# A change to a kernel

A Trainium2 kernel in raw Bass. Each change is traced through the code before it is run; then its result is given, and at the end why.

## The inputs

From the reference program:

~~~python
D_MODEL = 1024
BATCH = 1
SEQ = 1024
DEPTH = 1
CHUNK = 64
MIX_WIDTH = D_MODEL
CONV_WIDTH = MIX_WIDTH // 2
POOL_WIDTH = MIX_WIDTH - CONV_WIDTH
CONV_HEADS = 8
CONV_K = 3
POOL_WINDOWS = (2, 4, 8, 16)
POOL_GROUPS = len(POOL_WINDOWS)
POOL_GROUP_WIDTH = POOL_WIDTH // POOL_GROUPS
IN_PROJ_WIDTH = 3 * CONV_WIDTH + POOL_WIDTH
D_FF = 4 * D_MODEL
EPS = 1e-6
kernel_name = "hybrid_shortconv_multipool_block"
_drawn_inputs = setup_inputs
def setup_inputs(seed: int = 0) -> dict:
    key = jax.random.key(seed)
    ks = jax.random.split(key, 12)
    f32 = jnp.float32
    x = jax.random.normal(ks[0], (BATCH, SEQ, D_MODEL), f32)
    norm_mix_g = 1.0 + 0.05 * jax.random.normal(ks[1], (DEPTH, D_MODEL), f32)
    w_in = jax.random.normal(ks[2], (DEPTH, D_MODEL, IN_PROJ_WIDTH), f32) * D_MODEL ** -0.5
    conv_w = jax.random.normal(ks[3], (DEPTH, CONV_K, CONV_WIDTH), f32) * CONV_K ** -0.5
    pool_w = jax.random.normal(ks[4], (DEPTH, POOL_GROUPS, POOL_GROUP_WIDTH, POOL_GROUP_WIDTH), f32) * POOL_GROUP_WIDTH ** -0.5
    pool_scale = 1.0 + 0.1 * jax.random.normal(ks[5], (DEPTH, POOL_WIDTH), f32)
    w_out = jax.random.normal(ks[6], (DEPTH, MIX_WIDTH, D_MODEL), f32) * MIX_WIDTH ** -0.5
    norm_mlp_g = 1.0 + 0.05 * jax.random.normal(ks[7], (DEPTH, D_MODEL), f32)
    w_ff1 = jax.random.normal(ks[8], (DEPTH, D_MODEL, D_FF), f32) * D_MODEL ** -0.5
    w_ff2 = jax.random.normal(ks[9], (DEPTH, D_FF, D_MODEL), f32) * D_FF ** -0.5
    norm_final_g = 1.0 + 0.05 * jax.random.normal(ks[10], (D_MODEL,), f32)
    return {"x": x, "norm_mix_g": norm_mix_g, "w_in": w_in, "conv_w": conv_w,
            "pool_w": pool_w, "pool_scale": pool_scale, "w_out": w_out,
            "norm_mlp_g": norm_mlp_g, "w_ff1": w_ff1, "w_ff2": w_ff2,
            "norm_final_g": norm_final_g}
def setup_inputs(seed=0):
    import zlib
    import numpy as np
    out = dict(_drawn_inputs(seed))
    spreads = {}
    factors = {}
    for name, (base, spread) in spreads.items():
        noise = np.random.default_rng([zlib.crc32(name.encode()), seed]).standard_normal(out[name].shape)
        drawn = base * np.exp(spread * noise) if base else spread * noise
        out[name] = __import__('jax').numpy.asarray(drawn.astype(out[name].dtype))
    for name, factor in factors.items():
        out[name] = (out[name] * factor).astype(out[name].dtype)
    return out
~~~

## The kernel

This version passes the check below. Parts that the changes do not touch are left out, as marked.

~~~python
from contextlib import ExitStack
import concourse.bass as bass
from concourse import mybir
P = 128
T = 1024
D = 1024
HALF = 512
TILES = T // P
DB = D // P
KC = 4
D_FF = 4 * D
CHUNKS = D_FF // (KC * P)
CONV = 512
WINDOWS = (2, 4, 8, 16)
TAPS = 3
EPS = 1e-6
PAD = 16
STAGES = 4
UP_SLOTS = 2
MIX_UNITS = [("v", 0), ("v", 1), ("v", 2), ("v", 3), ("h", 0), ("pw", 0), ("c", 0), ("b", 0),
             ("h", 1), ("c", 1), ("b", 1), ("h", 2), ("c", 2), ("b", 2), ("h", 3), ("c", 3), ("b", 3)]
MIX_COLUMN = {"h": 0, "b": CONV, "c": 2 * CONV, "v": 3 * CONV}
MIX_LOADS = [("v", 0), ("v", 1), ("v", 2), ("out", 4), ("v", 3), ("out", 5), ("h", 0), ("out", 6),
# ... lines 24 to 26 left out
CHUNK_LOADS = [("ff1", 0), ("ff1", 1), ("ff2", 0), ("ff1", 2), ("ff2", 1), ("ff1", 3), ("ff2", 2), ("ff2", 3)]
N_MIX_LOADS = len(MIX_LOADS)
N_CHUNK_LOADS = len(CHUNK_LOADS)
assert N_CHUNK_LOADS % STAGES == 0
UP_BANKS, DOWN_BANKS = 2, 4
G_PAIR = 0
G_PW = 4
G_POOL = G_PW + 8
G_CONV = G_POOL + 16
G_MLP = G_CONV + 16
UP_ORDER = [u for u in MIX_UNITS if u not in (("v", 0), ("v", 1), ("pw", 0))]
S_MLP = 2 * len(UP_ORDER)
ORDER_FIRST = [(0, 0), (1, 0), (0, 1), (1, 1), (2, 0), (2, 1), (3, 0), (3, 1)]
ORDER_LATER = [(j, h) for j in range(KC) for h in range(2)]
LAST_OF_UNIT = {order_id: {j: max(i for i, (u, _) in enumerate(order) if u == j) for j in range(KC)}
                for order_id, order in (("first", ORDER_FIRST), ("later", ORDER_LATER))}
A_MLP = 16
N_CONV_BLOCKS = CONV // P
ROW_TAPS, ROW_SCALE, ROW_GAIN, N_ROWS = 0, 12, 16, 24
ROWS_BANK = 5
WARM_BANK = 4
WARM = (2, 0, 0, 0, 4)
def up_group(unit, half):
    return 2 * UP_ORDER.index(unit) + half
def load_number(c, pos):
    return N_MIX_LOADS + N_CHUNK_LOADS * c + pos
def build(nc, x, norm_mix_g, w_in, conv_w, pool_w, pool_scale, w_out, norm_mlp_g, w_ff1, w_ff2,
          norm_final_g, out):
    F32, F32R = mybir.dt.float32, mybir.dt.float32r
    ACT, ALU = mybir.ActivationFunctionType, mybir.AluOpType
# ... lines 57 to 60 left out
    with ExitStack() as ctx:
        def sb(name, shape, dt=F32):
            return ctx.enter_context(nc.sbuf_tensor(name, shape, dt))
        def sem(name):
            return ctx.enter_context(nc.semaphore(name))
# ... lines 66 to 71 left out
        down_lo = sb("down_lo", [P, KC, D], F32R)
        up_hi = sb("up_hi", [P, UP_SLOTS, D], F32R)
        up_lo = sb("up_lo", [P, UP_SLOTS, D], F32R)
        raw = sb("raw", [P, STAGES, D])
        scratch = sb("scratch", [P, 3, PAD + T])
# ... lines 77 to 79 left out
        rows = sb("rows", [N_ROWS, P])
        cols = sb("cols", [P, N_ROWS])
        ones = sb("ones", [P, P])
        warm = sb("warm", [P, HALF])
        rstd_row = sb("rstd_row", [P, T])
        sumsq = sb("sumsq", [P, 2, 3 * TILES])
        half_mean = sb("half_mean", [P, 3 * TILES])
        meansq = sb("meansq", [P, 3 * TILES])
        root = sb("root", [P, 3 * TILES])
        guess = sb("guess", [P, 3 * TILES])
        newton = sb("newton", [P, 2, 3 * TILES])
        rstd = sb("rstd", [P, 3 * TILES])
        psum = [ctx.enter_context(nc.psum_tensor(f"bank{b}", [P, HALF], F32)) for b in range(8)]
        row = [scratch[:, i, PAD:PAD + T] for i in range(3)]
        gain = row[2]
        diagonal = row[2].rearrange("p (m t) -> p m t", t=P)
        x_landed = [sem(f"x_landed{m}") for m in range(TILES)]
        raw_landed = [sem(f"raw_landed{s}") for s in range(STAGES)]
        gain_landed, rows_landed, stored = sem("gain_landed"), sem("rows_landed"), sem("stored")
        ident_zeroed, ident_ready, consts_ready = sem("ident_zeroed"), sem("ident_ready"), sem("consts_ready")
        cols_transposed, cols_ready = sem("cols_transposed"), sem("cols_ready")
        ones_ready, w_gained = sem("ones_ready"), sem("w_gained")
        diagonal_ready, rstd_spread, rstd_row_ready = sem("diagonal_ready"), sem("rstd_spread"), sem("rstd_row_ready")
        squared, mean_ready, root_ready = sem("squared"), sem("mean_ready"), sem("root_ready")
        table_loaded = sem("table_loaded")
        squared_late = sem("squared_late")
        half_mean_ready, h_ready = sem("half_mean_ready"), sem("h_ready")
        newton_step, rstd_ready, normed = sem("newton_step"), sem("rstd_ready"), sem("normed")
        transposed, xt_hi_ready, xt_ready = sem("transposed"), sem("xt_hi_ready"), sem("xt_ready")
        w_hi_ready, w_ready = sem("w_hi_ready"), sem("w_ready")
        up_done, down_done = sem("up_done"), sem("down_done")
        bank_read = [sem(f"bank_read{b}") for b in range(UP_BANKS + DOWN_BANKS)]
        window_added, head_ready, pooled = sem("window_added"), sem("head_ready"), sem("pooled")
        u_hi_ready, u_ready = sem("u_hi_ready"), sem("u_ready")
        tap_done, y_ready = sem("tap_done"), sem("y_ready")
        squared_relu = sem("squared_relu")
        act_hi_ready, act_ready = sem("act_hi_ready"), sem("act_ready")
        def up_bank(s):
            return s % UP_BANKS
        def down_bank(g):
            return UP_BANKS + g % DOWN_BANKS
        def transpose_bank(norm, m, q):
            return (6, 7, 0, 1)[(2 * m + q) % 4] if norm == 0 else 6 + q
        def wait_group(eng, kind, base, step, c=0):
            eng.wait_ge(up_done if kind == "up" else down_done, base + 1 + step * c)
        def wait_bank_read(eng, kind, base, step, c=0):
            if kind == "up":
                i = base // UP_BANKS
                unit = UP_ORDER[i] if base < S_MLP else None
                gates = sum(u[0] == "b" for u in UP_ORDER[:i])
                if unit and unit[0] == "b":
                    eng.wait_ge(y_ready, 2 * unit[1] + base % 2 + 1)
                else:
                    eng.wait_ge(bank_read[up_bank(base)], i - gates + 1 + step // UP_BANKS * c)
            elif G_PW <= base < G_POOL:
                eng.wait_ge(act_ready, base - G_PW + 1)
            else:
                maps = 2 if base >= G_POOL else 0
                eng.wait_ge(bank_read[down_bank(base)], base // DOWN_BANKS - maps + 1 + step // DOWN_BANKS * c)
        def wait_unit(eng, unit):
            if unit == ("pw", 0):
                wait_group(eng, "down", G_PW + 7, 0)
            elif unit in UP_ORDER:
                wait_group(eng, "up", up_group(unit, 1), 0)
            else:
                wait_group(eng, "down", G_PAIR + 2 + unit[1], 0)
        def split_target(what, c, u=None):
            kind, j = what
            if kind in ("out", "ff2"):
                return down_hi[:, j % KC, :], down_lo[:, j % KC, :], D
            if kind == "ff1":
                slot = (len(MIX_UNITS) + j) % UP_SLOTS
            else:
                slot = MIX_UNITS.index(what) % UP_SLOTS
            width = KC * P if kind == "pw" else D
            return up_hi[:, slot, 0:width], up_lo[:, slot, 0:width], width
        block = ctx.enter_context(nc.Block())
        @block.sync
        def _(sp):
            def load(n0, per_chunk, what, c):
                kind, j = what
                slot = n0 % STAGES
                if n0 >= STAGES:
                    sp.wait_ge(w_ready, n0 - STAGES + 1 + per_chunk * c)
                dst = raw[:, slot, :]
                if kind == "out":
                    src = w_out[0, j * P:(j + 1) * P, :]
                elif kind == "ff2":
                    src = w_ff2[0, bass.ds(c * (KC * P) + j * P, P), :]
                elif kind == "ff1":
                    dst = dst.rearrange("p (k e) -> p k e", e=P)
                    src = w_ff1_cols[:, :, bass.ds(c * (KC * P) + j * P, P)]
                elif kind == "pw":
                    dst = dst[:, 0:KC * P].rearrange("p (g e) -> p g e", e=P)
                    src = pool_w[0].rearrange("g c e -> c g e")
                else:
                    e0 = MIX_COLUMN[kind] + j * P
                    dst = dst.rearrange("p (k e) -> p k e", e=P)
                    src = w_in_cols[:, :, e0:e0 + P]
                sp.dma_start(dst, src).then_inc(raw_landed[slot], 16)
            def load_gain(g):
                sp.dma_start(gain, g.partition_broadcast(P)).then_inc(gain_landed, 16)
            def load_tile(m):
                sp.dma_start(stream[:, m, :], x_tiles[m]).then_inc(x_landed[m], 16)
# ... lines 184 to 211 left out
        def _(pool):
# ... lines 213 to 216 left out
            nc.gpsimd.affine_select(out=ident[:, :], in_=ident[:, :], compare_op=ALU.not_equal, fill=1.0,
                                    base=0, pattern=[[-1, P]], channel_multiplier=1).then_inc(ident_ready, 1)
            nc.gpsimd.memset(scratch[:, :, 0:PAD], 0.0).then_inc(consts_ready, 1)
            for t in range(WINDOWS[-1]):
                nc.gpsimd.memset(counts[:, t:t + 1], 1.0 / (t + 1)).then_inc(consts_ready, 1)
            pool.wait_ge(cols_ready, 1)
            for n, (kind, _) in enumerate(MIX_LOADS):
                if kind in MIX_COLUMN:
                    pool.wait_ge(raw_landed[n % STAGES], 16 * (n // STAGES + 1))
                    block_k = raw[:, n % STAGES, :].rearrange("p (k e) -> p k e", e=P)
# ... lines 227 to 229 left out
        N_CONSTS = 1 + WINDOWS[-1]
        @block.scalar
        def _(act):
            def split_hi(what, n0, per_chunk=0, c=0):
                hi, _, width = split_target(what, c)
                if what[0] in MIX_COLUMN:
                    act.wait_ge(w_gained, sum(kind in MIX_COLUMN for kind, _ in MIX_LOADS[:n0]) + 1)
                else:
                    act.wait_ge(raw_landed[n0 % STAGES], 16 * (n0 // STAGES + 1) + 16 * (per_chunk // STAGES) * c)
                nc.scalar.activation(hi, raw[:, n0 % STAGES, 0:width], ACT.Copy).then_inc(w_hi_ready, 1)
            def split_mix_hi(what):
                n = MIX_LOADS.index(what)
                if what[0] != "out":
                    u = MIX_UNITS.index(what)
                    if u >= UP_SLOTS:
                        wait_unit(act, MIX_UNITS[u - UP_SLOTS])
                elif what[1] < KC:
                    wait_group(act, "down", G_CONV - 1, 0)
                split_hi(what, n)
            def root_of_mean(q, at):
                act.wait_ge(mean_ready, q + 1)
                nc.scalar.activation(root[:, at], meansq[:, at], ACT.Sqrt).then_inc(root_ready, 1)
            def root_mean_square(norm, m):
                i = norm * TILES + m
                base = G_CONV if norm == 1 else G_MLP + 16 * (CHUNKS - 1)
                for half in range(2):
                    part = slice(half * HALF, (half + 1) * HALF)
                    wait_bank_read(act, "down", base + 2 * m + half, 0)
                    if norm == 1 and m >= 2:
                        act.wait_ge(transposed, 2 * TILES + 2 * (m - 1))
                    nc.scalar.activation(row[m % 2][:, part], stream[:, m, part], ACT.Square,
                                         accum_out=sumsq[:, half, i:i + 1]).then_inc(squared, 1)
                root_of_mean(i - TILES + 1, slice(i, i + 1))
            def transpose_hi(norm, m):
                for q in range(2):
                    n = 2 * (norm * TILES + m) + q
                    act.wait_ge(transposed, n + 1)
                    nc.scalar.activation(xt_hi[:, 4 * q:4 * q + 4, m * P:(m + 1) * P],
                                         psum[transpose_bank(norm, m, q)][:, :].rearrange(
                                             "p (k t) -> p k t", t=P),
                                         ACT.Copy).then_inc(xt_hi_ready, 1)
            def sum_of_squares(m):
                act.wait_ge(x_landed[m], 16)
                if m >= 2:
                    act.wait_ge(squared, m - 1)
                nc.scalar.activation(row[m % 2], stream[:, m, :], ACT.Square,
                                     accum_out=sumsq[:, 0, m:m + 1]).then_inc(squared, 1)
            act.wait_ge(ones_ready, 1)
            nc.scalar.activation(root[:, 0:1], ones[:, 0:1], ACT.Sqrt).then_inc(table_loaded, 1)
            act.dma_start(rows[ROW_GAIN:ROW_GAIN + DB, :],
                          norm_mix_g[0].rearrange("(k p) -> k p", p=P)).then_inc(rows_landed, 16)
            act.dma_start(rows[ROW_TAPS:ROW_TAPS + 12, :],
                          conv_w[0].rearrange("t (j p) -> (t j) p", p=P)).then_inc(rows_landed, 16)
            act.dma_start(rows[ROW_SCALE:ROW_SCALE + 4, :],
                          pool_scale[0].rearrange("(j p) -> j p", p=P)).then_inc(rows_landed, 16)
            transpose_hi(0, 0)
            act.wait_ge(cols_transposed, 1)
            nc.scalar.activation(cols[:, :], psum[ROWS_BANK][:, 0:N_ROWS], ACT.Copy).then_inc(cols_ready, 1)
            transpose_hi(0, 1)
            split_mix_hi(("v", 0))
            transpose_hi(0, 2)
            transpose_hi(0, 3)
            for m in range(4):
                sum_of_squares(m)
            transpose_hi(0, 4)
            split_mix_hi(("v", 1))
            act.wait_ge(table_loaded, 1)
            root_of_mean(0, slice(0, TILES))
            for m in range(5, TILES):
                transpose_hi(0, m)
            for half in range(2):
                act.wait_ge(rstd_spread, half + 1)
                nc.scalar.activation(rstd_row[:, half * HALF:(half + 1) * HALF], psum[6 + half][:, :],
                                     ACT.Copy).then_inc(rstd_row_ready, 1)
            split_mix_hi(("v", 2))
            for j in range(KC):
                if j >= 1:
                    split_mix_hi([("v", 3), ("h", 0), ("pw", 0)][j - 1])
                split_mix_hi(("out", KC + j))
                act.wait_ge(pooled, j + 1)
                nc.scalar.activation(act_hi[:, j, :], row[1 + j % 2], ACT.Copy).then_inc(u_hi_ready, 1)
            for j in range(N_CONV_BLOCKS):
                if j == 0:
                    split_mix_hi(("c", 0))
                    for i in range(8):
                        g = G_PW + i
                        wait_group(act, "down", g, 0)
                        nc.scalar.activation(act_hi[:, i // 2, (i % 2) * HALF:(i % 2 + 1) * HALF],
                                             psum[down_bank(g)][:, :], ACT.Copy,
                                             scale=cols[:, ROW_SCALE + i // 2:ROW_SCALE + i // 2 + 1]).then_inc(act_hi_ready, 1)
                split_mix_hi(("b", j))
                if j < 3:
                    split_mix_hi(("h", j + 1))
                    if j >= 1:
                        split_mix_hi(("out", 2 * j - 1))
                else:
                    wait_unit(act, ("c", 3))
                    split_hi(CHUNK_LOADS[0], load_number(0, 0))
                for half in range(2):
                    act.wait_ge(y_ready, 2 * j + half + 1)
                    nc.scalar.activation(act_hi[:, j, half * HALF:(half + 1) * HALF],
                                         row[0][:, half * HALF:(half + 1) * HALF],
                                         ACT.Copy).then_inc(act_hi_ready, 1)
                if j < 3:
                    split_mix_hi(("c", j + 1))
                    if j < 2:
                        split_mix_hi(("out", 2 * j))
                else:
                    wait_unit(act, ("b", 3))
                    split_hi(CHUNK_LOADS[1], load_number(0, 1))
            for m in range(TILES):
                root_mean_square(1, m)
                if m >= 2:
                    transpose_hi(1, m - 2)
            def relu(order, c, i):
                k, half = order[i]
                act.wait_ge(squared_relu, i - 1 + 8 * c) if not (isinstance(c, int) and c == 0 and i < 2) else None
                wait_group(act, "up", S_MLP + i, 8, c)
                r = row[0][:, (i % 2) * HALF:(i % 2 + 1) * HALF]
                nc.scalar.activation(r, psum[up_bank(i)][:, :], ACT.Relu).then_inc(bank_read[up_bank(i)], 1)
                wait_bank_read(act, "up", S_MLP + i, 8, c)
                nc.scalar.activation(act_hi[:, k, half * HALF:(half + 1) * HALF], r,
                                     ACT.Square).then_inc(act_hi_ready, 1)
            def split_ff1(j, c, order_id):
                wait_group(act, "up", S_MLP + LAST_OF_UNIT[order_id][j - 2], 8, c)
                pos = CHUNK_LOADS.index(("ff1", j))
                split_hi(("ff1", j), load_number(0, pos), N_CHUNK_LOADS, c)
            def split_ff2(k, c):
                pos = CHUNK_LOADS.index(("ff2", k))
                split_hi(("ff2", k), load_number(0, pos), N_CHUNK_LOADS, c)
            def split_next_ff1(c):
                for j in range(2):
                    wait_group(act, "up", S_MLP + LAST_OF_UNIT["later"][2 + j], 8, c)
                    split_hi(("ff1", j), load_number(1, j), N_CHUNK_LOADS, c)
            transpose_hi(1, TILES - 2)
            transpose_hi(1, TILES - 1)
            wait_group(act, "down", G_MLP - 1, 0)
            relu(ORDER_FIRST, 0, 0)
            split_ff2(0, 0)
            relu(ORDER_FIRST, 0, 1)
            relu(ORDER_FIRST, 0, 2)
            split_ff1(2, 0, "first")
            relu(ORDER_FIRST, 0, 3)
            split_ff2(1, 0)
            split_ff1(3, 0, "first")
            relu(ORDER_FIRST, 0, 4)
            split_ff2(2, 0)
            split_ff2(3, 0)
            for i in range(5, 8):
                relu(ORDER_FIRST, 0, i)
            split_next_ff1(0)
            def chunk(c):
                wait_group(act, "down", G_MLP - 1, 16, c)
                for j in range(KC):
                    if j in (1, 2):
                        split_ff1(j + 1, c, "later")
                    if j == 0:
                        split_ff2(0, c)
                    elif j < 3:
                        split_ff2(j, c)
                    else:
                        split_ff2(3, c)
                    relu(ORDER_LATER, c, 2 * j)
# ... lines 393 to 400 left out
        def _(dve):
            def split_lo(what, n0, per_chunk=0, c=0):
                hi, lo, width = split_target(what, c)
                dve.wait_ge(w_hi_ready, n0 + 1 + per_chunk * c)
                nc.vector.tensor_tensor(lo, raw[:, n0 % STAGES, 0:width], hi.bitcast(F32),
                                        ALU.subtract).then_inc(w_ready, 1)
            def split_mix_lo(what):
                split_lo(what, MIX_LOADS.index(what))
            def reciprocal_root(q, at):
                dve.wait_ge(root_ready, q + 1)
# ... lines 411 to 424 left out
            def normalise(norm, m):
# ... lines 426 to 438 left out
                if norm == 1:
                    nc.vector.scalar_tensor_tensor(row[m % 2], stream[:, m, :], rstd[:, at], gain,
                                                   ALU.mult, ALU.mult).then_inc(normed, 1)
                else:
                    for half in range(2):
                        part = slice(half * HALF, (half + 1) * HALF)
                        nc.vector.scalar_tensor_tensor(stream[:, m, part], stream[:, m, part], rstd[:, at],
                                                       gain[:, part], ALU.mult, ALU.mult).then_inc(normed, 1)
            def transpose_lo(norm, m):
                for q in range(2):
                    n = 2 * (norm * TILES + m) + q
                    hi = xt_hi[:, 4 * q:4 * q + 4, m * P:(m + 1) * P]
                    dve.wait_ge(xt_hi_ready, n + 1)
                    nc.vector.tensor_tensor(xt_lo[:, 4 * q:4 * q + 4, m * P:(m + 1) * P],
                                            psum[transpose_bank(norm, m, q)][:, :].rearrange(
                                                "p (k t) -> p k t", t=P),
                                            hi.bitcast(F32), ALU.subtract).then_inc(xt_ready, 1)
            def add_group(base, i, c=0, first=False):
                g = base + i
                dst = stream[:, i // 2, (i % 2) * HALF:(i % 2 + 1) * HALF]
                if not first:
                    wait_bank_read(dve, "down", g - 16, 16, c)
                wait_group(dve, "down", g, 16, c)
                nc.vector.tensor_tensor(dst, psum[down_bank(g)][:, :], dst,
                                        ALU.add).then_inc(bank_read[down_bank(g)], 1)
            transpose_lo(0, 0)
            transpose_lo(0, 1)
            transpose_lo(0, 2)
            split_mix_lo(("v", 0))
            transpose_lo(0, 3)
            for m in range(4, TILES):
                dve.wait_ge(x_landed[m], 16)
                if m >= 5:
                    dve.wait_ge(squared_late, m - 4)
                nc.vector.tensor_tensor_reduce(out=row[2], in0=stream[:, m, :], in1=stream[:, m, :],
                                               scale=1.0, scalar=0.0, op0=ALU.mult, op1=ALU.add,
                                               accum_out=sumsq[:, 0, m:m + 1]).then_inc(squared_late, 1)
                if m == 5:
                    transpose_lo(0, 4)
                    split_mix_lo(("v", 1))
            dve.wait_ge(squared, 4)
            dve.wait_ge(squared_late, 4)
            nc.vector.tensor_scalar(meansq[:, 0:TILES], sumsq[:, 0, 0:TILES], 1.0 / D, EPS, ALU.mult,
                                    ALU.add).then_inc(mean_ready, 1)
            reciprocal_root(0, slice(0, TILES))
            dve.wait_ge(ident_ready, 1)
            for m in range(TILES):
                nc.vector.tensor_scalar(diagonal[:, m, :], ident[:, :], rstd[:, m:m + 1], None,
                                        ALU.mult).then_inc(diagonal_ready, 1)
            for m in range(5, TILES):
                transpose_lo(0, m)
            def from_psum(row_part, psum_part, rstd_part, done):
                nc.vector.tensor_tensor(row_part, psum_part, rstd_part, ALU.mult).then_inc(done, 1)
            split_mix_lo(("v", 2))
            dve.wait_ge(consts_ready, N_CONSTS)
            dve.wait_ge(rstd_row_ready, 2)
            added = 0
            for j in range(KC):
                w = WINDOWS[j]
                for half in range(2):
                    part = slice(half * HALF, (half + 1) * HALF)
                    kind, g = ("down", G_PAIR + 2 * half + j) if j < 2 else ("up", up_group(("v", j), half))
                    bank = down_bank(g) if j < 2 else up_bank(g)
                    wait_group(dve, kind, g, 0)
                    if j >= 1:
                        dve.wait_ge(pooled, j)
                    from_psum(row[0][:, part], psum[bank][:, :], rstd_row[:, part], bank_read[bank])
                for half in range(2):
                    if j < 2:
                        wait_bank_read(dve, "down", G_PAIR + 2 * half + j, 0)
                    else:
                        wait_bank_read(dve, "up", up_group(("v", j), half), 0)
                if j >= 1:
                    dve.wait_ge(u_ready, j)
                src = 0
                for i in range(j + 1):
                    dst = 1 + i % 2
                    shift = 1 << i
                    nc.vector.tensor_tensor(row[dst], scratch[:, src, PAD:PAD + T],
                                            scratch[:, src, PAD - shift:PAD + T - shift],
                                            ALU.add).then_inc(window_added, 1)
# ... lines 520 to 538 left out
            for j in range(N_CONV_BLOCKS):
                for half in range(2):
                    part = slice(half * HALF, (half + 1) * HALF)
                    s = up_group(("h", j), half)
                    if j == 0:
                        dve.wait_ge(pooled, KC)
                    else:
                        dve.wait_ge(act_ready, 8 + 2 * j)
                    wait_group(dve, "up", s, 0)
                    from_psum(row[0][:, part], psum[up_bank(s)][:, :], rstd_row[:, part],
                              bank_read[up_bank(s)])
                for half in range(2):
                    part = slice(half * HALF, (half + 1) * HALF)
                    wait_bank_read(dve, "up", up_group(("h", j), half), 0)
                    nc.vector.tensor_tensor(row[0][:, part], row[0][:, part], rstd_row[:, part],
                                            ALU.mult).then_inc(h_ready, 1)
                if j == 0:
                    split_mix_lo(("c", 0))
                    for i in range(8):
                        g, part = G_PW + i, slice((i % 2) * HALF, (i % 2 + 1) * HALF)
                        dve.wait_ge(act_hi_ready, i + 1)
                        nc.vector.scalar_tensor_tensor(act_lo[:, i // 2, part], psum[down_bank(g)][:, :],
                                                       cols[:, ROW_SCALE + i // 2:ROW_SCALE + i // 2 + 1],
                                                       act_hi[:, i // 2, part].bitcast(F32),
                                                       ALU.mult, ALU.subtract).then_inc(act_ready, 1)
                split_mix_lo(("b", j))
                for half in range(2):
                    part = slice(half * HALF, (half + 1) * HALF)
                    s = up_group(("c", j), half)
                    dve.wait_ge(h_ready, 2 * j + half + 1)
                    if half == 0 and j >= 1:
                        dve.wait_ge(tap_done, 8 * j)
                    wait_group(dve, "up", s, 0)
                    nc.vector.tensor_tensor(row[1][:, part], psum[up_bank(s)][:, :], row[0][:, part],
                                            ALU.mult).then_inc(bank_read[up_bank(s)], 1)
                if j == 0:
                    for i in range(16):
                        add_group(G_POOL, i, first=True)
                if j < 3:
                    split_mix_lo(("h", j + 1))
                    if j >= 1:
                        split_mix_lo(("out", 2 * j - 1))
                else:
                    split_lo(CHUNK_LOADS[0], load_number(0, 0))
                for half in range(2):
                    part = slice(half * HALF, (half + 1) * HALF)
                    wait_bank_read(dve, "up", up_group(("c", j), half), 0)
                    for tap in range(TAPS):
                        lag = TAPS - 1 - tap
                        z = scratch[:, 1, PAD + half * HALF - lag:PAD + (half + 1) * HALF - lag]
                        weight = cols[:, ROW_TAPS + 4 * tap + j:ROW_TAPS + 4 * tap + j + 1]
                        if tap == 0:
                            nc.vector.tensor_scalar(row[0][:, part], z, weight, None,
                                                    ALU.mult).then_inc(tap_done, 1)
                        else:
                            nc.vector.scalar_tensor_tensor(row[0][:, part], z, weight, row[0][:, part],
                                                           ALU.mult, ALU.add).then_inc(tap_done, 1)
# ... lines 596 to 598 left out
                for half in range(2):
                    part = slice(half * HALF, (half + 1) * HALF)
                    s = up_group(("b", j), half)
                    dve.wait_ge(tap_done, 8 * j + 4 * half + 4)
                    wait_group(dve, "up", s, 0)
                    nc.vector.tensor_tensor(row[0][:, part], psum[up_bank(s)][:, :], row[0][:, part],
                                            ALU.mult).then_inc(y_ready, 1)
                    dve.wait_ge(y_ready, 2 * j + half + 1)
# ... lines 607 to 622 left out
            def square(order, c, i):
                k, half = order[i]
                part = slice(half * HALF, (half + 1) * HALF)
                side = slice((i % 2) * HALF, (i % 2 + 1) * HALF)
                wait_bank_read(dve, "up", S_MLP + i, 8, c)
                if not (isinstance(c, int) and c == 0 and i < 2):
                    dve.wait_ge(act_ready, A_MLP - 1 + i + 8 * c)
                nc.vector.tensor_tensor(row[1][:, side], row[0][:, side], row[0][:, side],
# ... lines 631 to 635 left out
            def split_chunk_lo(what, c):
                split_lo(what, load_number(0, CHUNK_LOADS.index(what)), N_CHUNK_LOADS, c)
            transpose_lo(1, TILES - 2)
            transpose_lo(1, TILES - 1)
# ... lines 640 to 652 left out
            def down(c):
                for i in range(16):
                    add_group(G_MLP, i, c)
                    if i in (2, 4):
                        j = i // 2 - 1
                        split_lo(("ff1", j), load_number(1, j), N_CHUNK_LOADS, c)
            def chunk(c):
                for j in range(KC):
                    if j in (1, 2):
                        split_chunk_lo(("ff1", j + 1), c)
                    split_chunk_lo(("ff2", j), c)
                    square(ORDER_LATER, c, 2 * j)
                    square(ORDER_LATER, c, 2 * j + 1)
# ... lines 666 to 668 left out
                down(c)
            chunk(CHUNKS - 1)
            for m in range(TILES):
                add_group(G_MLP, 2 * m, CHUNKS - 1)
                add_group(G_MLP, 2 * m + 1, CHUNKS - 1)
                normalise(2, m)
        @block.tensor
        def _(pe):
            def products(dst, stationary, moving, first, last):
                (s_hi, s_lo), (m_hi, m_lo) = stationary, moving
                nc.tensor.matmul(dst, s_hi, m_hi, start=first, stop=False)
                nc.tensor.matmul(dst, s_hi, m_lo, start=False, stop=False)
                return nc.tensor.matmul(dst, s_lo, m_hi, start=False, stop=last)
            def transpose_tile(norm, m):
                if norm == 0:
                    pe.wait_ge(x_landed[m], 16)
                else:
                    pe.wait_ge(normed, m + 1)
                for q in range(2):
                    n = 2 * (norm * TILES + m) + q
                    reuse = 4 if norm == 0 else 2
                    if n >= reuse:
                        pe.wait_ge(xt_ready, n - reuse + 1)
                    for k in range(4):
                        at = (4 * q + k) * P
                        src = stream[:, m, at:at + P] if norm == 0 else row[m % 2][:, at:at + P]
                        last = nc.tensor.transpose(psum[transpose_bank(norm, m, q)][:, k * P:(k + 1) * P],
                                                   src, ident[:, :])
                    last.then_inc(transposed, 1)
            def wait_bank_free(kind, base, step=0, c=0):
                banks = UP_BANKS if kind == "up" else DOWN_BANKS
                if base >= banks:
                    wait_bank_read(pe, kind, base - banks, step, c)
            def up_product(slot, half, bank, done, between={}):
                for k in range(DB):
                    if k in between:
                        between[k]()
                    cols_k = slice(k * P, (k + 1) * P)
                    part = slice(half * HALF, (half + 1) * HALF)
                    last = products(psum[bank][:, :],
                                    (up_hi[:, slot, cols_k], up_lo[:, slot, cols_k]),
                                    (xt_hi[:, k, part], xt_lo[:, k, part]), k == 0, k == DB - 1)
                last.then_inc(done, 1)
            def mix_up(unit, half):
                s = up_group(unit, half)
                if half == 0:
                    pe.wait_ge(w_ready, MIX_LOADS.index(unit) + 1)
                wait_bank_free("up", s)
                up_product(MIX_UNITS.index(unit) % UP_SLOTS, half, up_bank(s), up_done)
            def down_product(base, i, c, weight_load, act_base, positions):
                g, m, n = base + i, i // 2, i % 2
                wait_bank_free("down", g, 16, c)
                for k in range(KC):
                    if i == 0:
                        load0, per_chunk = weight_load(k)
                        pe.wait_ge(w_ready, load0 + 1 + per_chunk * c)
                    if i in (0, TILES):
                        pe.wait_ge(act_ready, act_base + positions[(k, i // TILES)] + 1 + 8 * c)
                    last = products(psum[down_bank(g)][:, :],
                                    (act_hi[:, k, m * P:(m + 1) * P], act_lo[:, k, m * P:(m + 1) * P]),
                                    (down_hi[:, k, n * HALF:(n + 1) * HALF],
                                     down_lo[:, k, n * HALF:(n + 1) * HALF]), k == 0, k == KC - 1)
                last.then_inc(down_done, 1)
            later = {kh: i for i, kh in enumerate(ORDER_LATER)}
            early = {kh: i for i, kh in enumerate(ORDER_FIRST)}
            def transpose_rows():
                pe.wait_ge(rows_landed, 48)
                nc.tensor.transpose(psum[ROWS_BANK][:, 0:N_ROWS], rows[:, :],
                                    ident[0:N_ROWS, 0:N_ROWS]).then_inc(cols_transposed, 1)
            def warm_up(n):
                for _ in range(n):
                    nc.tensor.matmul(psum[WARM_BANK][:, :], ones[:, :], warm[:, :], start=True, stop=True)
            pe.wait_ge(ones_ready, 2)
            warm_up(WARM[0])
            pe.wait_ge(ident_ready, 1)
            def pair(j, half, between={}):
                if half == 0:
                    pe.wait_ge(w_ready, MIX_LOADS.index(("v", j)) + 1)
                pe.wait_ge(xt_ready, 8 * (half + 1))
                up_product(j, half, down_bank(G_PAIR + 2 * half + j), down_done, between)
            def spread_rstd():
                pe.wait_ge(ones_ready, 1)
                pe.wait_ge(xt_ready, 2 * TILES)
                pe.wait_ge(diagonal_ready, TILES)
                for m in range(TILES):
                    last = nc.tensor.matmul(psum[6 + m // 4][:, (m % 4) * P:(m % 4 + 1) * P], ones[:, :],
                                            diagonal[:, m, :], start=True, stop=True)
                    if m % 4 == 3:
                        last.then_inc(rstd_spread, 1)
# ... lines 758 to 765 left out
            pair(0, 1, {4: spread_rstd})
            pe.wait_ge(cols_ready, 1)
            pair(1, 1)
            for unit in MIX_UNITS[2:5]:
                for half in range(2):
                    mix_up(unit, half)
            def pooling_maps(i0):
                slot = MIX_UNITS.index(("pw", 0)) % UP_SLOTS
                for i in range(i0, i0 + 4):
                    g, j, part = G_PW + i, i // 2, slice((i % 2) * HALF, (i % 2 + 1) * HALF)
                    wait_bank_free("down", g)
                    pe.wait_ge(u_ready, j + 1)
                    products(psum[down_bank(g)][:, :],
                             (up_hi[:, slot, j * P:(j + 1) * P], up_lo[:, slot, j * P:(j + 1) * P]),
                             (act_hi[:, j, part], act_lo[:, j, part]), True, True).then_inc(down_done, 1)
            pe.wait_ge(w_ready, MIX_LOADS.index(("pw", 0)) + 1)
            pooling_maps(0)
            mix_up(("c", 0), 0)
            pooling_maps(4)
            mix_up(("c", 0), 1)
            for i in range(16):
                down_product(G_POOL, i, 0, lambda k: (MIX_LOADS.index(("out", KC + k)), 0), 0, later)
            for unit in MIX_UNITS[7:]:
                for half in range(2):
                    mix_up(unit, half)
            for m in range(TILES):
                for n in range(2):
                    down_product(G_CONV, 2 * m + n, 0, lambda k: (MIX_LOADS.index(("out", k)), 0), 8, later)
                if m >= 2:
                    transpose_tile(1, m - 2)
            def mlp_up(order, i, c, between={}):
                j, half = order[i]
                if (j, 0) == order[i]:
                    pos = CHUNK_LOADS.index(("ff1", j))
                    pe.wait_ge(w_ready, load_number(0, pos) + 1 + N_CHUNK_LOADS * c)
                wait_bank_free("up", S_MLP + i, 8, c)
                up_product((len(MIX_UNITS) + j) % UP_SLOTS, half, up_bank(i), up_done, between)
            def mlp_down(c, positions):
                for i in range(16):
                    down_product(G_MLP, i, c,
                                 lambda k: (load_number(0, CHUNK_LOADS.index(("ff2", k))), N_CHUNK_LOADS),
                                 A_MLP, positions)
            pe.wait_ge(xt_ready, 2 * TILES + 8)
            mlp_up(ORDER_FIRST, 0, 0, {4: lambda: transpose_tile(1, TILES - 2)})
            mlp_up(ORDER_FIRST, 1, 0, {1: lambda: transpose_tile(1, TILES - 1)})
            pe.wait_ge(xt_ready, 2 * TILES + 16)
            for i in range(2, 8):
                mlp_up(ORDER_FIRST, i, 0)
            mlp_down(0, early)
            with pe.Fori(1, CHUNKS) as c:
                for i in range(8):
                    mlp_up(ORDER_LATER, i, c)
                mlp_down(c, later)
_INS = ["x", "norm_mix_g", "w_in", "conv_w", "pool_w", "pool_scale", "w_out", "norm_mlp_g", "w_ff1", "w_ff2",
        "norm_final_g"]
def kernel(**inputs):
    import numpy as _np
    import concourse.bacc as _bacc
    from concourse import mybir as _mybir
    from concourse.bass_utils import run_bass_kernel_spmd as _run
    nc = _bacc.Bacc("TRN2", target_bir_lowering=False, num_devices=1,
                     dynamic_dma_scratch_size=1024)
    arrays, args = {}, []
    for name in _INS:
        a = _np.ascontiguousarray(inputs[name])
        arrays[f"in_{name}"] = a
        args.append(nc.dram_tensor(f"in_{name}", a.shape, _mybir.dt.from_np(a.dtype), kind="ExternalInput").ap())
    args.append(nc.dram_tensor("out_y", (1, T, D), _mybir.dt.float32, kind="ExternalOutput").ap())
    build(nc, *args)
    r = _run(nc, [arrays], core_ids=[0])
    return r.results[0]["out_y"]
~~~

## The check

Each version is built for the chip and then run in the instruction-level simulator with its race detector on. The run must end, and the outputs must be finite and agree with the reference within bounds. A version can fail by a data race, a semaphore race, a deadlock, NaN or inf, wrong values, a read of memory that it has not written, or a refusal by the build. The simulator fills memory that was never written with NaN and refuses most reads of bytes that still belong to an earlier tile.

## Change 1, to the kernel above

~~~diff
--- before.py
+++ after.py
@@ -108,14 +108,14 @@
         transposed, xt_hi_ready, xt_ready = sem("transposed"), sem("xt_hi_ready"), sem("xt_ready")
         w_hi_ready, w_ready = sem("w_hi_ready"), sem("w_ready")
         up_done, down_done = sem("up_done"), sem("down_done")
-        bank_read = [sem(f"bank_read{b}") for b in range(UP_BANKS + DOWN_BANKS)]
+        bank_read = [sem(f"bank_read{b}") for b in range(8)]
         window_added, head_ready, pooled = sem("window_added"), sem("head_ready"), sem("pooled")
         u_hi_ready, u_ready = sem("u_hi_ready"), sem("u_ready")
         tap_done, y_ready = sem("tap_done"), sem("y_ready")
         squared_relu = sem("squared_relu")
         act_hi_ready, act_ready = sem("act_hi_ready"), sem("act_ready")
         def up_bank(s):
-            return s % UP_BANKS
+            return (6 + s % UP_BANKS) if s // UP_BANKS == UP_ORDER.index(("v", 3)) else s % UP_BANKS
         def down_bank(g):
             return UP_BANKS + g % DOWN_BANKS
         def transpose_bank(norm, m, q):
@@ -126,8 +126,12 @@
             if kind == "up":
                 i = base // UP_BANKS
                 unit = UP_ORDER[i] if base < S_MLP else None
-                gates = sum(u[0] == "b" for u in UP_ORDER[:i])
-                if unit and unit[0] == "b":
+                if i > UP_ORDER.index(("v", 3)):
+                    i -= 1
+                gates = sum(u[0] == "b" for u in UP_ORDER[:base // UP_BANKS])
+                if unit == ("v", 3):
+                    eng.wait_ge(bank_read[up_bank(base)], 1)
+                elif unit and unit[0] == "b":
                     eng.wait_ge(y_ready, 2 * unit[1] + base % 2 + 1)
                 else:
                     eng.wait_ge(bank_read[up_bank(base)], i - gates + 1 + step // UP_BANKS * c)
@@ -293,9 +297,10 @@
                 sum_of_squares(m)
             transpose_hi(0, 4)
             split_mix_hi(("v", 1))
+            transpose_hi(0, 5)
             act.wait_ge(table_loaded, 1)
             root_of_mean(0, slice(0, TILES))
-            for m in range(5, TILES):
+            for m in range(6, TILES):
                 transpose_hi(0, m)
             for half in range(2):
                 act.wait_ge(rstd_spread, half + 1)
@@ -476,6 +481,8 @@
                 if m == 5:
                     transpose_lo(0, 4)
                     split_mix_lo(("v", 1))
+                elif m == 6:
+                    transpose_lo(0, 5)
             dve.wait_ge(squared, 4)
             dve.wait_ge(squared_late, 4)
             nc.vector.tensor_scalar(meansq[:, 0:TILES], sumsq[:, 0, 0:TILES], 1.0 / D, EPS, ALU.mult,
@@ -485,7 +492,7 @@
             for m in range(TILES):
                 nc.vector.tensor_scalar(diagonal[:, m, :], ident[:, :], rstd[:, m:m + 1], None,
                                         ALU.mult).then_inc(diagonal_ready, 1)
-            for m in range(5, TILES):
+            for m in range(6, TILES):
                 transpose_lo(0, m)
             def from_psum(row_part, psum_part, rstd_part, done):
                 nc.vector.tensor_tensor(row_part, psum_part, rstd_part, ALU.mult).then_inc(done, 1)
@@ -697,7 +704,11 @@
                     last.then_inc(transposed, 1)
             def wait_bank_free(kind, base, step=0, c=0):
                 banks = UP_BANKS if kind == "up" else DOWN_BANKS
-                if base >= banks:
+                if kind == "up" and base < S_MLP and up_bank(base) >= 6:
+                    pe.wait_ge(rstd_row_ready, up_bank(base) - 5)
+                elif kind == "up" and base >= banks and up_bank(base - banks) != up_bank(base):
+                    wait_bank_read(pe, kind, base - 2 * banks, 0)
+                elif base >= banks:
                     wait_bank_read(pe, kind, base - banks, step, c)
             def up_product(slot, half, bank, done, between={}):
                 for k in range(DB):
~~~

### Trace

1. The diff, hunk by hunk.
- `bank_read` grows from 6 to 8 semaphores. `up_bank(s)` returns 6 or 7 when `s // UP_BANKS` equals `UP_ORDER.index(("v", 3))`.
- `wait_bank_read` lowers the unit count by one past v3, and has its own branch for v3.
- ACT: `transpose_hi(0, 5)` moves ahead of `root_of_mean(0, ...)`.
- DVE: `transpose_lo(0, 5)` moves into the sum-of-squares loop at m == 6. The later loops of both engines start at 6.
- PE: `wait_bank_free` gets a branch on `rstd_row_ready` for banks 6 and 7, and a branch that looks back two units.

2. Numbers. `UP_ORDER` is v2, v3, h0, c0, b0, h1, c1, b1, h2, c2, b2, h3, c3, b3: 14 units, so `S_MLP` = 28. The index of v3 is 1. The new mapping therefore fires for arguments 2 and 3 and for no others. Two more semaphores leave the total below the 256 on the core, of which some are reserved.

3. Does PE overwrite live data when v3 goes to banks 6 and 7? Their earlier contents are the norm-0 transposes and then the `spread_rstd` output. `spread_rstd` waits `xt_ready` 16 before writing. ACT reads bank 6 with increment `rstd_row_ready` to 1 and bank 7 with increment to 2. The PE waits are `up_bank(base) - 5`, so 1 for s=2 and 2 for s=3. Each matches its bank, and those waits close it.

4. Is bank 0 or 1 reused too early by h0? For s=4, `up_bank(2)` = 6 differs from `up_bank(4)` = 0, so the wait is `wait_bank_read(pe, "up", 0, 0)`. There i=0, and the wait is `bank_read[0] >= 1`, which is the read of v2. For s=5 it is `bank_read[1] >= 1`. For c0, s=6: base 4, i is 2 lowered to 1, wait 2; the reads are v2 and h0. Good.

5. A middle and a last mix trip. DVE after h1, base 10: i=5 lowered to 4, gates 1, wait 4. The increments on `bank_read[0]` are v2, h0, c0, h1 = 4. For c3, base 24: i=12 lowered to 11, gates 3, wait 9. The increments are v2 plus four h and four c = 9. The DVE waits for v3 are `bank_read[6] >= 1` and `bank_read[7] >= 1`, and `from_psum` increments exactly these. The mix counts agree.

6. Does the moved tile 5 transpose form a cycle? PE's tile 5 has n=10 and 11, waiting `xt_ready` 7 and 8, which are met by `transpose_lo(0, 3)`. ACT's `transpose_hi(0, 5)` waits `transposed` 11 and 12. DVE does `transpose_lo(0, 4)` and split v1 at m == 5, before it waits `xt_hi_ready` 11 and 12 at m == 6. ACT has issued the hi half of v1 before tile 5. ACT's `root_of_mean` waits for DVE's mean, and that comes after tile 5 on both engines. PE's exact interleaving with the pairs is in lines 758 to 765, left out; the two splits which the pairs need stand before tile 5 in both ACT and DVE order. No cycle appears in the printed lines.

7. Norm-1 transposes also use banks 6 and 7. `transpose_tile(1, m)` waits `normed`. Part of `normalise` is left out, but its printed `normed` increment is a DVE instruction. DVE has waited the v3 `bank_read` semaphores much earlier on its own queue. The old v3 data is finished with by then.

8. Who else calls `up_bank`? The MLP calls it with a chunk-local index, not with `S_MLP + i`. `mlp_up` has `up_product(..., up_bank(i), up_done, between)`. `relu` has `psum[up_bank(i)]` and `.then_inc(bank_read[up_bank(i)], 1)`. For i=2 and 3, `i // UP_BANKS` is 1, the index of v3, so PE writes banks 6 and 7, and ACT reads them and increments `bank_read[6]` and `bank_read[7]`. Data goes to and comes from the same bank, so the value itself is consistent. Is bank 6 free at that time? PE waits `pe.wait_ge(xt_ready, 2 * TILES + 16)`, i.e. 32, before i=2, so all transposes have been read.

9. Do the waits follow that bank? `relu` calls `wait_bank_read(act, "up", S_MLP + i, 8, c)`. For i=2 the base is 30. `up_bank(30)`: 30 // 2 = 15, not 1, so bank 0. In the function i=15 lowered to 14, `UP_ORDER[:15]` has four b units, and the wait is 14 - 4 + 1 = 11 on `bank_read[0]`.

10. Increments of `bank_read[0]` up to there: 9 from the mix units by step 5. MLP i=0 uses `up_bank(0)` = 0 and gives 10. Its own wait is base 28: 14 lowered to 13, minus 4, plus 1 = 10, which is met. MLP i=1 does the same on bank 1. MLP i=2 increments `bank_read[6]` to 2, leaving `bank_read[0]` at 10.

11. Could some other instruction bring it to 11? The next user of bank 0 is `relu(ORDER_FIRST, 0, 4)`, later on ACT's own queue, behind the unmet wait. The b units increment `y_ready`, not `bank_read`. The DVE `from_psum` and c products are all counted already. `add_group` increments `down_bank` indices 2 to 5 only. So ACT stops in `relu(ORDER_FIRST, 0, 2)` between its Relu and its Square.

12. The others. DVE's `square` for i=2 has the same wait, base 30, for 11. PE for i=4 calls `wait_bank_free("up", 32)`; banks agree at 0, so it waits base 30, again 11. PE can do i=2 and i=3 and then stops. None of the three can increment `bank_read[0]`. The left-out lines of `square` stand after its printed wait, so they do not help.

13. Is anything wrong before that point? Relu i=0 and i=1 use different halves of `row[0]`; i=2 waits `squared_relu` 1 before it overwrites the first half. The new PSUM accesses before the stop are ordered by steps 3, 4, 7 and 8. No earlier race or illegal operand was found; PE, ACT and DVE may all access banks 6 and 7.

14. Forecast: the mix part should run through with correct counts. The first MLP chunk then blocks on every schedule, because reads of i=2 are counted on `bank_read[6]` while all three engines wait for 11 on `bank_read[0]`, which stays at 10. A deadlock is expected.

Verdict before the run: it deadlocks (chance of passing: 3 in 100).

### Result

The version deadlocked.

~~~text
DeadlockException: Deadlock detected!
simulate(): machine quiescent with 6 timeline(s) still parked — deadlock:
  Core 0: ACT waits for an instruction of its own.
  The program has branches, so an instruction said to be still to come may never run.
  Core 0: ACT is stuck at I-557 (Activation, kernel.py:356): bank_read0 (Sem142) is 10 and must be >= 11. ACT I-573 (Activation, kernel.py:354) would add 1, but comes 10 instructions after this wait, on the same engine; 7 more instructions would add to it.
  Core 0: PE is stuck at I-3660 (EventSemaphore, just before kernel.py:686): w_ready (Sem139) is 28 and must be >= 29. DVE I-1495 (TensorTensor, kernel.py:410) would add 1, but comes 4 instructions after I-1489, where DVE is stuck; 20 more instructions would add to it.
  Core 0: SP is stuck at I-123 (DMACopy, kernel.py:183): w_ready (Sem139) is 28 and must be >= 29. DVE I-1495 (TensorTensor, kernel.py:410) would add 1, but comes 4 instructions after I-1489, where DVE is stuck; 20 more instructions would add to it.
  Core 0: DVE is stuck at I-1489 (EventSemaphore, just before kernel.py:637): bank_read0 (Sem142) is 10 and must be >= 11. ACT I-573 (Activation, kernel.py:354) would add 1, but comes 10 instructions after I-557, where ACT is stuck; 7 more instructions would add to it.
  Core 0: PL is stuck at I-4470 (EventSemaphore, just after kernel.py:231): barrier_Pool_Activation_PE_DVE_SP_gather (Sem96) is 0 and must be >= 4. SP I-4467 (Drain, just after kernel.py:213) would add 1, but comes 40 instructions after I-123, where SP is stuck; 3 more instructions would add to it.
~~~

## Trying a fix

Steps 8 to 10 found it: bank_read0 stands at 10 and ACT at I-557 needs 11, because `relu` and `mlp_up` pass the local `i` to `up_bank`, sending MLP i=2 and 3 to banks 6 and 7. Both must pass `S_MLP + i`, as the waits do.

~~~diff
--- before.py
+++ after.py
@@ -352,5 +352,6 @@
                 wait_group(act, "up", S_MLP + i, 8, c)
                 r = row[0][:, (i % 2) * HALF:(i % 2 + 1) * HALF]
-                nc.scalar.activation(r, psum[up_bank(i)][:, :], ACT.Relu).then_inc(bank_read[up_bank(i)], 1)
+                nc.scalar.activation(r, psum[up_bank(S_MLP + i)][:, :],
+                                     ACT.Relu).then_inc(bank_read[up_bank(S_MLP + i)], 1)
                 wait_bank_read(act, "up", S_MLP + i, 8, c)
                 nc.scalar.activation(act_hi[:, k, half * HALF:(half + 1) * HALF], r,
@@ -811,5 +812,5 @@
                     pe.wait_ge(w_ready, load_number(0, pos) + 1 + N_CHUNK_LOADS * c)
                 wait_bank_free("up", S_MLP + i, 8, c)
-                up_product((len(MIX_UNITS) + j) % UP_SLOTS, half, up_bank(i), up_done, between)
+                up_product((len(MIX_UNITS) + j) % UP_SLOTS, half, up_bank(S_MLP + i), up_done, between)
             def mlp_down(c, positions):
                 for i in range(16):
~~~

`S_MLP` is even and `(S_MLP + i) // 2` is at least 14, so the MLP alternates between banks 0 and 1 again. The read of i=2 brings `bank_read[0]` to 11, and each chunk adds four reads per bank, matching the step `4 * c`. Banks 6 and 7 keep one counted read each, for v3. The remaining risk is a use of `up_bank` in a left-out line, or a later fault that the deadlock hid; both look small. Chance of passing: 93 in 100.

The patched version passed the check.

The run confirms the cure: the two hunks pass together, were not tried singly, and the patched version was not run on a chip. Banks 6 and 7 for v3 and the earlier tile 5 transposes stay; no order is added and nothing is given up. "Both must pass `S_MLP + i`" is too strong: by the printed `up_bank`, `i % UP_BANKS` would also give banks 0 and 1.

## Why change 1 failed

The rule comes from code and message: a count is met only by increments to that same semaphore. Before the change `up_bank` was `s % UP_BANKS` and `S_MLP` is even, so a local and a global index gave the same bank. A chip would hang too, since the Trainium skill's page on debugging hangs names unsatisfiable semaphore waits as a cause (not run).

The trace in hindsight. The forecast was right and by the real cause; steps 8 to 10 decided it, and their counts 9, 10 and 11 hold.

Step 12 is false in "waits base 30, again 11" as PE's stopping point. In `mlp_up` the `w_ready` wait comes first: for i=4, unit (2, 0), it needs 25 + 3 + 1 = 29, and the message shows PE there with 28. Step 14 repeats it in "all three engines wait for 11"; only ACT and DVE do.

Step 6 rested partly on left-out PE lines. The run got past the moved tile 5 transposes, and the patched version keeps them and passes, which settles that doubt.

To carry over. When an index-to-bank function gains a special case, list every caller and check whether it passes a global or a local index. Then check that the increment and the matching wait name the same semaphore.
